# A change to a kernel

A Trainium2 kernel in raw Bass. Each change is traced through the code before it is run; then its result is given, and at the end why.

## The inputs

From the reference program:

~~~python
D_MODEL = 1024
BATCH = 1
SEQ = 512
DEPTH = 1
POOL_WINDOWS = (2, 4, 8, 16)
POOL_GROUPS = len(POOL_WINDOWS)
POOL_WIDTH = D_MODEL
POOL_GROUP = POOL_WIDTH // POOL_GROUPS
SGU_CHUNK = 128
SGU_WIDTH = D_MODEL
SGU_HEADS = 8
SGU_HEAD_DIM = SGU_WIDTH // SGU_HEADS
N_BRANCHES = 2
IN_WIDTH = POOL_WIDTH + 2 * SGU_WIDTH + N_BRANCHES * D_MODEL
D_FF = 2816
CONV_WIDTH = 3
PLE_DIM = 256
EPS = 1e-6
DEPTH_2 = 2
N_MIXERS = 2
A_HEADS = 16
A_KV_HEADS = 2
A_HEAD_DIM = 64
WINDOW = 128
BLOCK = 128
NUM_BUCKETS = 32
MAX_DISTANCE = 128
B_HEADS = 16
Q_LORA = 256
KV_LORA = 128
QK_NOPE = 64
QK_ROPE = 32
V_DIM = 64
ROPE_BASE = 10000.0
NEG = -1e30
N_A_LAYERS = (DEPTH_2 + 1) // 2
N_B_LAYERS = DEPTH_2 // 2
A_IN_COLS = (A_HEADS + 2 * A_KV_HEADS) * A_HEAD_DIM
B_IN_COLS = Q_LORA + KV_LORA + QK_ROPE
_drawn_inputs = setup_inputs
def setup_inputs(seed=0):
    out = dict(first_inputs(seed))
    for name, value in second_inputs(seed + 1).items():
        if name != "x":
            out[name + "_2"] = value
    return out
def setup_inputs(seed=0):
    import zlib
    import numpy as np
    out = dict(_drawn_inputs(seed))
    spreads = {}
    factors = {'sgu_norm': 8.0,
     'b_spatial': 3.188,
     'conv_b': 3.411,
     'ple_norm': 6.614,
     'a_q_gain_2': 6.822,
     'a_k_gain_2': 6.367,
     'a_sinks_2': 3.137,
     'b_q_norm_2': 8.0,
     'b_kv_norm_2': 5.158,
     'b_q_gain_2': 8.0,
     'b_k_gain_2': 7.998}
    for name, (base, spread) in spreads.items():
        noise = np.random.default_rng([zlib.crc32(name.encode()), seed]).standard_normal(out[name].shape)
        drawn = base * np.exp(spread * noise) if base else spread * noise
        out[name] = __import__('jax').numpy.asarray(drawn.astype(out[name].dtype))
    for name, factor in factors.items():
        out[name] = (out[name] * factor).astype(out[name].dtype)
    return out
~~~

## The kernel

This version passes the check below. Parts that the changes do not touch are left out, as marked.

~~~python
import math
from contextlib import ExitStack
import numpy as np
import concourse.bass as bass
from concourse import mybir
F32 = mybir.dt.float32
F32R = mybir.dt.float32r
BF16 = mybir.dt.bfloat16
I32 = mybir.dt.int32
ALU = mybir.AluOpType
ACT = mybir.ActivationFunctionType
AX = mybir.AxisListType
T, D, DFF = 512, 1024, 2816
EPS = 1e-6
# ... lines 15 to 26 left out
        self.events, self.vacant, self.latest, self.final = {}, {}, {}, False
    def at(self, name):
        if name in self.events:
            return self.events[name]
        assert not self.final, name
        return None, 0
# ... lines 33 to 40 left out
    def up(self, *names, free=None):
        self.n += self.step
        event = (self.sem, self.n)
        if not self.table.final:
            for name in names:
                assert name not in self.table.events, name
                self.table.events[name] = event
            for name in free if isinstance(free, list) else [free] if free else []:
                self.table.vacant.setdefault(name, []).append(event)
        self.table.latest[self.engine] = event
        return self.sem, self.step
# ... lines 52 to 54 left out
    def wait_ge(self, sem, value):
        if value and self.known.get(sem.name, 0) < value:
            self.known[sem.name] = value
            self.e.wait_ge(sem, value)
# ... lines 59 to 65 left out
        self.slots, self.home, self.before = list(slots), home, before
        self.holder, self.i = [None] * len(slots), -1
    def take(self, name):
        assert name not in self.home, name
        self.i = (self.i + 1) % len(self.slots)
        self.home[name], self.before[name] = self.slots[self.i], self.holder[self.i]
        self.holder[self.i] = name
        return name
    def part(self, k):
        other = Ring(self.slots[-k:], self.home, self.before)
        other.holder = self.holder[-k:]
        self.slots, self.holder, self.i = self.slots[:-k], self.holder[:-k], -1
        return other
# ... lines 79 to 90 left out
    def square(src, k, c0, w=256):
# ... lines 92 to 95 left out
        for h, (c0, n) in enumerate(THIRDS):
# ... lines 97 to 134 left out
        tiles.append(("bg", i, [(0, 2, 384, a["b_w_uq_2"][0][:, 384 * i:384 * i + 384]),
                                (768, 1, 512, a["b_w_ukv_2"][0][:, 512 * i:512 * i + 512])]))
# ... lines 137 to 142 left out
def order(tiles):
    steps, home, before = [], {}, {}
    banks, tmps = Ring(range(8), home, before), Ring(range(3), home, before)
# ... lines 146 to 149 left out
    def do(*step):
        steps.append(step)
# ... lines 152 to 159 left out
    def next_tile(name, i, ahead=2):
        n = now["use"]
        assert tiles[n][0:2] == (name, i), (tiles[n][0:2], name, i)
        now["use"] += 1
        while now["split"] <= min(n + ahead, NW - 1):
            split()
            load()
        return n
# ... lines 168 to 178 left out
    def dense(names, n, K, src, vi=0, base=0, kw=0, scaled=False, wide=False, ring=None):
        ready = hkeys() if src == "H" else pkeys()
# ... lines 181 to 191 left out
    def scale(names):
# ... lines 193 to 227 left out
    def norm_begin_twice(nver, R):
# ... lines 229 to 238 left out
        def third():
# ... lines 240 to 253 left out
        for h, (c0, n) in enumerate(THIRDS):
# ... lines 255 to 505 left out
def out_partial(name, src, bases, keys, ring, next_tile, norm_step, add_x, do, after=None, sums=None, late=8):
    units = [(j, c) for j in range(4) for c in range(8)]
    held = {}
    def run(n):
        for j, c in units[:n]:
            base = bases[j % len(bases)]
            if c == 0:
                held[j] = next_tile(name, j, 1)
            b = ring.take((name, j, c))
            do("dense", b, held[j], 0, 2, src, keys(), base, c)
            norm_step()
            add_x(c, b, 1.0)
            if j == 3:
                if after:
                    after(c)
                if c < late:
                    sums(c)
            if c == 7:
                do("used", held[j])
        del units[:n]
    return run
def attend_a_order(steps, banks, tmps, next_tile, norm_step, hkeys, pv, xv, h_new, h_pair, stats, add_x, do, dense):
# ... lines 528 to 547 left out
            do("used", tile[g])
# ... lines 549 to 569 left out
    def attended(c):
        q = 8 + c % 4
        pv[q] += 1
        do("pair", q, pv[q], "bank", ("a_o", c), ("a_v", 2 * c + 1), ("ao", (c - 4) // 2, 7) if c > 3 else None)
# ... lines 574 to 585 left out
    scored, turned, summed = banks.part(2), banks.part(2), banks.part(1)
    LT, LV, LO = 2, 3, 7
    out_units = out_partial("ao", "P", [8, 10], lambda: [("p", q, pv[q]) for q in range(16)], banks, next_tile,
                            norm_step, add_x, do, lambda c: h_pair(c, "ffn_norm2_2", 0), lambda c: stats(c, "s1"))
    for i in range(16 + LV):
# ... lines 591 to 609 left out
        if i >= LV:
            values(i - LV)
# ... lines 612 to 614 left out
        if i >= LV and (i - LV) % 2:
            attended((i - LV) // 2)
        if i >= LO:
            out_units(2)
        if i == 11:
            h_new("s1")
    for ring in (scored, turned, summed, products[0]):
        banks.join(ring)
# ... lines 623 to 631 stand in the diff
    latent(2, n)
    banks.take(("b_kr",))
# ... lines 634 to 657 stand in the diff
        if (u, g % 2) == (1, 1):
# ... lines 659 to 668 stand in the diff
        if c % 4 == 0:
            tile["out"] = next_tile("bo", (i, c // 4), 1)
        b = ("bo", i, c)
        banks.take(b)
        do("b_out", b, tile["out"], i, c)
        add_x(c, b, 1.0)
        if i:
            h_pair(c, "ffn_norm2_2", 8)
# ... lines 677 to 731 stand in the diff
    h_new("s3")
    for ring in (scored, turned, summed):
        banks.join(ring)
    tmps.join(third)
# ... lines 736 to 741 left out
def build(nc, a, out, ctx):
# ... lines 743 to 746 left out
    at, maybe = table.at, table.maybe
# ... lines 748 to 751 left out
    steps, home, before = order(tiles)
# ... lines 753 to 762 left out
    ident, ones = sb("ident", [128, 128]), sb("ones", [128, 128])
# ... lines 764 to 771 left out
    sm = sb("sm", [128, 320])
    ropt = sb("ropt", [128, 8, 64])
    smi = sb("smi", [128, 4], I32)
    nt = sb("nt", [128, 32])
# ... lines 776 to 778 left out
    gq_a, gk_a, gq_b, gk_b = sm[:, 5:6], sm[:, 6:7], sm[:, 7:8], sm[:, 8:9]
    lo = sm[:, 9:10]
    mhalf, most = sm[:, 11:12], sm[:, 12:13]
# ... lines 782 to 785 left out
    rs4 = sm[:, 132:136]
    kr2 = sm[:, 136:140]
    mneg, sums, small = sm[:, 160:192], sm[:, 192:224], sm[:, 224:320]
    BS = nc.dram_tensor("bias_scratch", (16, 4, 128, 256), F32, kind="Internal").ap()
    PS = nc.dram_tensor("pos_scratch", (T + 128,), I32, kind="Internal").ap()
    bank_full = signal("pe", "s_bank_full")
    w_hi, pair_hi, act_out = signal("act", "s_w_hi"), signal("act", "s_pair_hi"), signal("act", "s_act_out")
    w_lo, pair_lo, dve_out = signal("dve", "s_w_lo"), signal("dve", "s_pair_lo"), signal("dve", "s_dve_out")
    x_new = signal("dve", "s_x_new")
    w_lo_pool, pool_out = signal("pool", "s_w_lo_pool"), signal("pool", "s_pool_out")
    landed = {n: signal("dma", "d_" + n, 16) for n in (
        "x0", "x1", "par", "sm", "pos", "pos2", "rb", "ws", "p", "fill", "bw", "out", "bias0", "bias1", "raw0", "raw1")}
    def f(ap):
        return ap.bitcast(F32)
    def bank(name):
        return BANK[home[name]][:, :]
    def tmp(name):
        return TMP[:, home[name], 16:528]
# ... lines 804 to 844 left out
    SEG = [(0, 128), (128, 384), (384, 640), (640, 896)]
# ... lines 846 to 858 left out
    v_scale, v_shift, y_scale = pkf[:, 0:16], pkf[:, 16:32], pkf[:, 32:48]
    lat, lat2, rs4sq = pkf[:, 48:56], pkf[:, 56:64], pkf[:, 64:68]
    fac = [pkf[:, 112 + 16 * x:128 + 16 * x] for x in range(2)]
    ss, ny_v, ny_y = ([pkf[:, z + 16 * x:z + 16 + 16 * x] for x in range(2)] for z in (144, 208, 240))
    nmax = [pkf[:, 72 + 4 * x:76 + 4 * x] for x in range(2)]
    qts = [x.rearrange("p (n h d) -> p n h d", n=4, h=2) for x in (mflat(0, 3)[:, 0:768], mflat(0, 3)[:, 768:1536])]
    kts = [x.rearrange("p (n h d) -> p n h d", n=4, h=2) for x in (mflat(3, 6)[:, 0:768], mflat(3, 6)[:, 768:1536])]
    QK = [[(Hh[:, 4 + 2 * x + e, :], Hl[:, 4 + 2 * x + e, :]) for e in range(2)] for x in range(2)]
    PT = [[[pflat(W, 1536 + 1280 * y + z0, 1536 + 1280 * y + z1) for W in (Ph, Pl)]
# ... lines 868 to 877 left out
    sc_b = 96 ** -0.5
# ... lines 879 to 891 left out
    def pe_program(pe):
        mm, turn = pe.e.matmul, pe.e.transpose
# ... lines 894 to 897 left out
        def vacant(name):
            for event in vacated(name):
                pe.wait_ge(*event)
            return bank(name)
        def four(o, src, part=128):
            for n in range(4):
                last = turn(o[0:part, 128 * n:128 * n + 128], src(n), ident[:, :])
            return last
# ... lines 906 to 913 left out
        for kind, *s in steps:
# ... lines 915 to 945 left out
            elif kind == "dense_wide":
                names, n, vi, K, src, keys, base, c0 = s
# ... lines 948 to 1052 left out
            elif kind == "a_k_turn":
# ... lines 1054 to 1056 left out
                four(o, lambda n: kd[:, n, g, :, :].rearrange("p u d -> p (u d)")).then_inc(*bank_full.up(("a_kt", g)))
            elif kind == "a_q_turn":
# ... lines 1059 to 1061 left out
                four(o, lambda n: qt[:, n, 128 * hp:128 * hp + 128]).then_inc(*bank_full.up(("a_qt", g, hp)))
            elif kind == "a_scores":
# ... lines 1064 to 1069 left out
                for m in range(2):
# ... lines 1071 to 1075 left out
                    ins.then_inc(*bank_full.up(("a_s", h, m)))
            elif kind == "a_turns":
# ... lines 1078 to 1084 left out
                ins.then_inc(*bank_full.up(("a_t", h, m)))
            elif kind == "a_values":
# ... lines 1087 to 1098 left out
                ins.then_inc(*bank_full.up(("a_v", h)))
            elif kind == "b_latent":
# ... lines 1101 to 1104 left out
                cc = slice(0, 128) if i == 2 else slice(128 * i, 128 * i + 128)
# ... lines 1106 to 1108 left out
                ins.then_inc(*bank_full.up(("b_c", i)))
            elif kind == "b_kr":
                n, keys = s
                wh, wl = weights(n, 0)
                o = vacant(("b_kr",))
                for k in range(8):
                    pe.wait_ge(*at(keys[k]))
                    ins = mm3(o[0:32, :], wh[:, k, 128:160], wl[:, k, 128:160], Hh[:, k, :], Hl[:, k, :], k == 0, k == 7)
# ... lines 1117 to 1129 stand in the diff
                o = vacant(("b_krt",))
                pe.wait_ge(*at("b_kr_raw"))
                for n in range(4):
                    ins = turn(o[:, 32 * n:32 * n + 32], tmp(("t_kr",))[0:32, 128 * n:128 * n + 128], ident[0:32, 0:32])
                ins.then_inc(*bank_full.up(("b_krt",), free=("t_kr",)))
            elif kind == "b_unit":
# ... lines 1136 to 1140 left out
                    ins = project(o, weights(n, 0), 192 * x, 192, (2 * half, 2 * half + 1), 256, 2, (Ph, Pl),
                                  [("b_cT", 0), ("b_cT", 1)])
                else:
                    ins = project(o, weights(n, 1), 256 * x, 256, (2 * half, 2 * half + 1), 256, 1,
# ... lines 1145 to 1158 stand in the diff
                o = vacant(("b_s", h, part))
                pe.wait_ge(*at(("b_qT", h)))
                pe.wait_ge(*at(("b_kT", h)))
                for n, z in PARTS_B[part]:
                    L, qs = 128 * (n + 1), slice(128 * n, 128 * n + 128)
                    mm(o[:, z:z + L], ql[0:96, qs], kh[0:96, 0:L], start=True, stop=False)
                    mm(o[:, z:z + L], qh[0:96, qs], kl[0:96, 0:L], start=False, stop=False)
                    ins = mm(o[:, z:z + L], qh[0:96, qs], kh[0:96, 0:L], start=False, stop=True)
                ins.then_inc(*bank_full.up(("b_s", h, part)))
            elif kind == "b_turns":
                h, part = s
                E = EB[h % 3]
                o = vacant(("b_t", h, part))
                pe.wait_ge(*at(("b_scaled", h)))
                for i, (j, n) in enumerate(TURNED_B[part]):
                    ins = turn(o[:, 128 * i:128 * i + 128], E[n][:, 128 * j:128 * j + 128], ident[:, :])
                ins.then_inc(*bank_full.up(("b_t", h, part), free=[("t_e", 2), ("t_e", 3)] if (h, part) == (14, 2) else ()))
            elif kind == "b_values":
# ... lines 1177 to 1191 left out
                ins.then_inc(*bank_full.up(("b_v", h)))
            elif kind == "b_out":
# ... lines 1194 to 1202 left out
                ins.then_inc(*bank_full.up(b))
    def act_program(act):
        run = act.e.activation
        def vacant(name):
            for event in vacated(name):
                act.wait_ge(*event)
            return tmp(name)
# ... lines 1210 to 1212 left out
        for kind, *s in steps:
            if kind == "mark":
                table.alias((s[0], "act"), "act")
            elif kind == "split":
                n, _ = s
                for i, (x, y) in enumerate(halves(n)):
                    act.wait_ge(*at(("raw", n)))
                    if n > 2:
                        act.wait_ge(*at(("used", n - 3)))
# ... lines 1222 to 1289 left out
            elif kind == "v":
# ... lines 1291 to 1294 left out
                for q in range(2):
                    ins = run(vv[:, 256 * q:256 * q + 256], o[:, 256 * q:256 * q + 256], ACT.Gelu,
                              scale=rs4[:, 2 * half + q:2 * half + q + 1])
# ... lines 1298 to 1363 left out
            elif kind == "a_kv":
# ... lines 1365 to 1369 left out
                act.wait_ge(*at(("rs4", "a")))
# ... lines 1371 to 1376 left out
                ins.then_inc(*pair_hi.up(("a_v_hi", half)))
            elif kind == "a_q_out":
# ... lines 1379 to 1382 left out
                run(sq, o, ACT.Square, scale=rs4[:, b:b + 1]).then_inc(*act_out.up(("a_qsq", g, b)))
                if g:
                    act.wait_ge(*at(("a_qt", g - 1, 1)))
                run(qt[:, b, :], o, ACT.Copy, scale=rs4[:, b:b + 1]).then_inc(
                    *act_out.up(("a_q", g, b), free=("aq", g, b)))
            elif kind == "a_k_turn":
                g, = s
                act.wait_ge(*at(("a_kt", g)))
                run(Ph[:, g, :], bank(("a_kt", g)), ACT.Copy, scale=gk_a8).then_inc(*pair_hi.up(("a_kT_hi", g)))
            elif kind == "a_q_turn":
# ... lines 1393 to 1397 left out
                run(QT[c % 4][0], bank(("a_qt", g, hp)), ACT.Copy, scale=gq_a).then_inc(*pair_hi.up(("a_qT_hi", c)))
            elif kind == "a_exp":
# ... lines 1400 to 1405 left out
                run(es, nm, ACT.Exp, bias=sinkc[:, h:h + 1]).then_inc(*act_out.up(("a_exp", h)))
            elif kind == "a_pt":
# ... lines 1408 to 1412 left out
                run(Ph[:, q, 0:w], bank(("a_t", h, m))[:, 0:w], ACT.Copy).then_inc(*pair_hi.up(("a_pt_hi", h, m)))
            elif kind == "b_begin":
                all_gone(("norm", "b"))
            elif kind == "b_latent":
                i, _, _ = s
                g = gain("b_q_norm_2", i) if i < 2 else gain("b_kv_norm_2", 0)
                sq = vacant(("t_bc", i))
                act.wait_ge(*at(("b_c", i)))
                run(Ph[:, i, :], bank(("b_c", i)), ACT.Copy, scale=g).then_inc(*pair_hi.up(("b_cT_hi", i)))
                run(sq, bank(("b_c", i)), ACT.Square).then_inc(*act_out.up(("b_csq", i)))
            elif kind == "b_kr":
# ... lines 1424 to 1429 stand in the diff
                for n in range(4):
                    ins = run(kr[:, n, :], bank(("b_krt",))[:, 32 * n:32 * n + 32], ACT.Copy, scale=rs4[:, n:n + 1])
                ins.then_inc(*act_out.up("b_krn", free=("b_krt",)))
            elif kind == "b_unit":
                g, u, _ = s
                x, half = g % 2, u % 2
                tb = slice(2 * half, 2 * half + 2)
                o, t = bank(("b_u", g, u)), vacant(("t_bu", g, u))
                act.wait_ge(*at(("b_u", g, u)))
                if u < 2:
# ... lines 1440 to 1442 left out
                    if g > 1:
                        act.wait_ge(*at(("b_kt", 2 * g - 3)))
                    run(qts[x][:, tb, :, :].rearrange("p n h d -> p n (h d)"), src, ACT.Copy).then_inc(
                        *act_out.up(("b_uqk", g, u), free=("b_u", g, u)))
                else:
                    b4 = o.rearrange("p (n h d) -> p n h d", n=2, h=2)
                    run(t[:, 0:256].rearrange("p (m d) -> p m d", m=4), o.rearrange("p (m d) -> p m d", m=4)[:, :, 0:64],
                        ACT.Square).then_inc(*act_out.up(("b_usq", g, u)))
# ... lines 1451 to 1457 stand in the diff
                        n = 2 * half + q
                        dst = vB[g % 4][0][:, n, :].rearrange("p (h d) -> p h d", d=64)[:, 0:3:2, :]
# ... lines 1460 to 1473 stand in the diff
                if h > 3:
                    act.wait_ge(*at(("b_rsum", h - 4)))
                for part in (1, 2) if late else (0,):
                    act.wait_ge(*at(("b_max", h, part)))
                    for n, z in PARTS_B[part]:
                        ins = run(E[n], E[n], ACT.Exp, bias=nmax[h % 2][:, n:n + 1], scale=-1.0,
                                  accum_out=sums[:, y + n:y + n + 1])
                    ins.then_inc(*act_out.up(("b_exp", h, part)))
            elif kind == "b_pt_hi":
                h, part = s
                w = 128 * len(TURNED_B[part])
                act.wait_ge(*at(("b_t", h, part)))
                if h > 1:
                    act.wait_ge(*at(("b_v", h - 2)))
                run(PT[h % 2][part][0], bank(("b_t", h, part))[:, 0:w], ACT.Copy).then_inc(
                    *pair_hi.up(("b_pT_hi", h, part)))
            elif kind == "b_attended":
                c, = s
                act.wait_ge(*at(("b_v", 2 * c + 1)))
                run(OB[c][0], bank(("b_o", c)), ACT.Copy).then_inc(*pair_hi.up(("hb_hi", c)))
    def dve_program(dve):
        tt, ts, stt, copy, reduce = (dve.e.tensor_tensor, dve.e.tensor_scalar, dve.e.scalar_tensor_tensor,
                                     dve.e.tensor_copy, dve.e.tensor_reduce)
        rsqrts = []
        def vacant(name):
            for event in vacated(name):
                dve.wait_ge(*event)
            return tmp(name)
# ... lines 1502 to 1504 left out
        def rsqrt(dst, src, n, name, free=None):
# ... lines 1506 to 1509 left out
            ts(v, src, 1.0 / n, EPS, ALU.mult, ALU.add).then_inc(*dve_out.up((name, "mean"), free=free))
            root(dst, name)
        def root(dst, name):
            w = dst.shape[1]
            v, u = nt[:, 0:w], nt[:, 16:16 + w]
            dve.wait_ge(*at((name, "mean")))
            ts(u.bitcast(I32), v.bitcast(I32), 1, None, ALU.logical_shift_right).then_inc(*dve_out.up((name, "half")))
            dve.wait_ge(*at((name, "half")))
            ts(dst.bitcast(I32), u.bitcast(I32), -1.0, float(0x5F3759DF), ALU.mult, ALU.add).then_inc(
                *dve_out.up((name, 0)))
            for i in range(3):
                dve.wait_ge(*at((name, i)))
                tt(u, dst, dst, ALU.mult).then_inc(*dve_out.up((name, i, "y2")))
                dve.wait_ge(*at((name, i, "y2")))
                stt(u, u, -0.5, v, ALU.mult, ALU.mult).then_inc(*dve_out.up((name, i, "vy2")))
                dve.wait_ge(*at((name, i, "vy2")))
                stt(dst, u, 1.5, dst, ALU.add, ALU.mult).then_inc(*dve_out.up(name if i == 2 else (name, i + 1)))
# ... lines 1527 to 1531 left out
        def low_of(name, q, ver, src, hi, free):
            dve.wait_ge(*at(hi))
            tt(Pl[:, q, :], src, f(Ph[:, q, :]), ALU.subtract).then_inc(*pair_lo.up(("p", q, ver), free=free))
        for kind, *s in steps:
# ... lines 1536 to 1771 left out
            elif kind == "trig":
                TWO_PI = 2 * math.pi
                c1 = float(np.float32(6.28125))
# ... lines 1775 to 1854 left out
            elif kind == "a_q_norm":
# ... lines 1856 to 1861 left out
                tt(qv, qv, rq.unsqueeze(2).broadcast_to([128, 16, 64]), ALU.mult).then_inc(*dve_out.up(("a_qn", g)))
            elif kind == "a_k_turn":
                g, = s
                dve.wait_ge(*at(("a_kT_hi", g)))
                stt(Pl[:, g, :], bank(("a_kt", g)), gk_a8, f(Ph[:, g, :]), ALU.mult, ALU.subtract).then_inc(
                    *pair_lo.up(("a_kT", g), free=("a_kt", g)))
            elif kind == "a_q_turn":
# ... lines 1869 to 1872 left out
                stt(ql, bank(("a_qt", g, hp)), gq_a, f(qh), ALU.mult, ALU.subtract).then_inc(
                    *pair_lo.up(("a_qT", c), free=("a_qt", g, hp)))
            elif kind == "a_soft":
# ... lines 1876 to 1878 left out
                for m in range(2):
# ... lines 1880 to 1884 left out
                    for n in (2 * m, 2 * m + 1):
                        z0, z1 = SEG[n]
                        c0 = SEG[2 * m][0]
# ... lines 1888 to 1891 left out
                ts(nm, mx, -1.0, None, ALU.mult).then_inc(*dve_out.up(("a_nmax", h)))
            elif kind == "a_norm":
# ... lines 1894 to 1897 left out
                tt(sums_, sums_, es, ALU.add).then_inc(*dve_out.up(("a_sum", h)))
                dve.wait_ge(*at(("a_sum", h)))
                dve.e.reciprocal(sums_, sums_).then_inc(*dve_out.up(("a_rsum", h)))
            elif kind == "a_pt":
# ... lines 1902 to 1904 left out
                tt(Pl[:, q, 0:w], bank(("a_t", h, m))[:, 0:w], f(Ph[:, q, 0:w]), ALU.subtract).then_inc(
                    *pair_lo.up(("p", q, ver), free=("a_t", h, m)))
            elif kind == "b_begin":
                all_gone(("norm", "b"))
            elif kind == "b_latent":
# ... lines 1910 to 1913 left out
                stt(Pl[:, i, :], bank(("b_c", i)), g, f(Ph[:, i, :]), ALU.mult, ALU.subtract).then_inc(
                    *pair_lo.up(("b_cT", i), free=("b_c", i)))
            elif kind == "b_kr_turn":
                dve.wait_ge(*at("b_krn"))
                dve.wait_ge(*at("rotations"))
                tt(kr_t0, kr, kr, ALU.mult).then_inc(*dve_out.up("b_krsq"))
# ... lines 1920 to 1925 stand in the diff
                tt(kr_t1[:, :, 16:32], kr[:, :, 0:16], s_[:, :, 16:32], ALU.mult).then_inc(*dve_out.up("b_kr_products"))
# ... lines 1927 to 1958 stand in the diff
                at0 = 8 * (u // 2) + 4 * half
                src = tmp(("t_bu", g, u))[:, 0:384 if u < 2 else 256].rearrange("p (m d) -> p m d", m=4)
                dve.wait_ge(*at(("b_usq", g, u)))
                if g > 1:
                    dve.wait_ge(*at(("b_F", g - 2)))
                reduce(ss[g % 2][:, at0:at0 + 4], src, AX.X, ALU.add).then_inc(
                    *dve_out.up(("b_uss", g, u), free=("t_bu", g, u)))
                if u > 1:
                    b4 = bank(("b_u", g, u)).rearrange("p (n h d) -> p n h d", n=2, h=2)
                    dve.wait_ge(*at(("b_v_hi", g, u)))
                    for q in range(2):
                        n = 2 * half + q
                        hi, lo_ = (W[:, n, :].rearrange("p (h d) -> p h d", d=64)[:, 0:3:2, :] for W in vB[g % 4])
# ... lines 1972 to 1983 stand in the diff
                dve.wait_ge(*at(("b_F", h // 2)))
                dve.wait_ge(*at(("b_s", h, part)))
                if h > 1:
                    dve.wait_ge(*at(("b_exp", h - 2, 2)))
                if h > 2:
                    dve.wait_ge(*at(("b_t", h - 3, 2)))
                if h == 2:
                    for n in (3, 2):
                        for event in vacated(("t_e", n)):
                            dve.wait_ge(*event)
                for n, z in PARTS_B[part]:
                    L, i = 128 * (n + 1), 2 * n + h % 2
                    ins = dve.e.tensor_tensor_reduce(E[n], bank(("b_s", h, part))[:, z:z + L], maskb[:, 512 - L:512],
                                                     F[:, i:i + 1], most, ALU.add, ALU.min, nm[:, n:n + 1])
                ins.then_inc(*dve_out.up(("b_max", h, part), free=("b_s", h, part)))
            elif kind == "b_pt_lo":
                h, part = s
                w = 128 * len(TURNED_B[part])
                hi, lo_ = PT[h % 2][part]
                dve.wait_ge(*at(("b_pT_hi", h, part)))
                tt(lo_, bank(("b_t", h, part))[:, 0:w], f(hi), ALU.subtract).then_inc(
                    *pair_lo.up(("b_pT", h, part), free=("b_t", h, part)))
            elif kind == "b_sum":
                h, = s
                y = 4 * (h % 4)
                dve.wait_ge(*at(("b_exp", h, 2)))
                dve.e.reciprocal(sums[:, y:y + 4], sums[:, y:y + 4]).then_inc(*dve_out.up(("b_rsum", h)))
            elif kind == "b_attended":
                c, = s
                dve.wait_ge(*at(("hb_hi", c)))
                tt(OB[c][1], bank(("b_o", c)), f(OB[c][0]), ALU.subtract).then_inc(
                    *pair_lo.up(("hb", c), free=("b_o", c)))
    def pool_program(pool):
        memset, select, tt = pool.e.memset, pool.e.affine_select, pool.e.tensor_tensor
        for kind, *s in steps:
            if kind == "mark":
                table.alias((s[0], "pool"), "pool")
            elif kind == "consts":
                memset(ident[:, :], 0.0).then_inc(*pool_out.up("ident0"))
# ... lines 2023 to 2031 left out
                memset(maskb[:, :], 0.0).then_inc(*pool_out.up("maskb0"))
# ... lines 2033 to 2038 left out
                memset(TMP[:, :, 0:16], 0.0).then_inc(*pool_out.up("const"))
            elif kind == "split":
                n, low = s
                if low == "pool":
                    for i, (x, y) in enumerate(halves(n)):
                        pool.wait_ge(*at(("w_hi", n, i)))
                        pool.wait_ge(*at(("used", n - 3)))
                        tt(Wl[:, n % 3, x:y], RAW[:, n % 2, x:y], f(Wh[:, n % 3, x:y]), ALU.subtract).then_inc(
                            *w_lo_pool.up(*([("w_lo", n)] if i else [])))
            elif kind == "stats":
                nv, c, _ = s
                if c:
                    pool.wait_ge(*at(("sq_in", nv, c)))
                    pool.wait_ge(*at(("sq", nv, c - 1)))
                    tt(SQ, SQ, tmp(("t_sq", nv, c)), ALU.add).then_inc(
                        *pool_out.up(("sq", nv, c), free=("t_sq", nv, c)))
            elif kind == "stats2":
                c, _ = s
                if c:
                    pool.wait_ge(*at(("sq2_in", c)))
                    pool.wait_ge(*at(("sq2", c - 1)))
                    tt(SQ2, SQ2, tmp(("t_sq2", c)), ALU.add).then_inc(*pool_out.up(("sq2", c), free=("t_sq2", c)))
            elif kind == "v_norm":
                pool.wait_ge(*at("ws_landed"))
                select(out=wsp, in_=wsp, compare_op=ALU.is_ge, fill=0.0, base=0, pattern=[[0, 8], [-1, 128]],
                       channel_multiplier=1).then_inc(*pool_out.up("ws_masked"))
            elif kind == "bias_consts":
# ... lines 2066 to 2070 left out
                ins.then_inc(*pool_out.up("bounds"))
                memset(rb2[:, 16:32], 0.0).then_inc(*pool_out.up("rb_zero"))
            elif kind == "a_begin":
# ... lines 2074 to 2078 left out
                ins.then_inc(*pool_out.up("a_pad"))
            elif kind == "a_norm":
# ... lines 2081 to 2086 left out
                tt(v, v, rs[:, 1:4].unsqueeze(2).broadcast_to([128, 3, 256]), ALU.mult).then_inc(
                    *pool_out.up(("a_scaled", h)))
            elif kind == "b_begin":
# ... lines 2090 to 2094 left out
                ins.then_inc(*pool_out.up("b_pad"))
            elif kind == "b_rotate":
                g, = s
                q = qts[g % 2]
                t0 = pki[:, 128:384].bitcast(F32).rearrange("p (n h d) -> p n h d", n=4, h=2)
                t1, t2 = (x.rearrange("p (n h d) -> p n h d", n=4, h=2) for x in (krt[:, :], M[:, 7, 384:512]))
                c_, s_ = (table_of(0, i).unsqueeze(2).broadcast_to([128, 4, 2, 32]) for i in range(2))
                pool.wait_ge(*at("b_krot"))
                if g:
                    pool.wait_ge(*at(("b_rot", g - 1)))
# ... lines 2105 to 2107 left out
                tt(t1, q[:, :, :, 80:96], s_[:, :, :, 0:16], ALU.mult)
                tt(t2, q[:, :, :, 64:80], s_[:, :, :, 16:32], ALU.mult).then_inc(
                    *pool_out.up(("b_rot_products", g)))
                pool.wait_ge(*at(("b_rot_products", g)))
# ... lines 2112 to 2137 stand in the diff
                tt(kts[x][:, :, :, 64:96], krot.unsqueeze(2).broadcast_to([128, 4, 2, 32]),
                   rk_.unsqueeze(3).broadcast_to([128, 4, 2, 32]), ALU.mult)
                kf = kts[x].rearrange("p n h d -> p (n h) d")
                pool.wait_ge(*at(("b_uqk", g, 3)))
                tt(kf[:, :, 0:64], kf[:, :, 0:64], fk.unsqueeze(2).broadcast_to([128, 8, 64]), ALU.mult).then_inc(
                    *pool_out.up(("b_ks", g)))
            elif kind == "b_sum":
# ... lines 2145 to 2147 left out
                for n in range(4):
                    ins = tt(E[n], E[n], sums[:, y + n:y + n + 1].broadcast_to([128, 128 * (n + 1)]), ALU.mult)
                ins.then_inc(*pool_out.up(("b_scaled", h)))
    def out_m(i):
        return M[:, 2 * i:2 * i + 2, :].rearrange("p a b -> p (a b)").rearrange("p (n d) -> p n d", n=4)
    def sp_program(sp):
        dma = sp.e.dma_start
        pos = flat(a["positions_2"])
        for kind, *s in steps:
# ... lines 2157 to 2179 left out
            elif kind == "small_loads":
# ... lines 2181 to 2185 left out
                dma(smi[:, :], pos.rearrange("(n p) -> p n", p=128)).then_inc(*landed["sm"].up())
                dma(sinkc, a["a_sinks_2"].broadcast_to([128, 16])).then_inc(*landed["sm"].up())
                for name, d in (("a_q_gain_2", gq_a), ("a_k_gain_2", gk_a)):
                    gcol = flat(a[name]).rearrange("(n o) -> n o", o=1)
                    dma(d[0:64, :], gcol).then_inc(*landed["sm"].up())
                    dma(d[64:128, :], gcol).then_inc(*landed["sm"].up())
                for i, (name, d, row) in enumerate((("b_q_gain_2", gq_b, grow_q), ("b_k_gain_2", gk_b, grow_k))):
                    dma(d[0:64, :], flat(a[name]).rearrange("(n o) -> n o", o=1)[0:64, :]).then_inc(*landed["sm"].up())
                    dma(row, a[name][:, 64:96].broadcast_to([128, 32])).then_inc(
# ... lines 2195 to 2279 left out
~~~

## The check

Each version is built for the chip and then run in the instruction-level simulator with its race detector on. The run must end, and the outputs must be finite and agree with the reference within bounds. A version can fail by a data race, a semaphore race, a deadlock, NaN or inf, wrong values, a read of memory that it has not written, or a refusal by the build. The simulator fills memory that was never written with NaN and refuses most reads of bytes that still belong to an earlier tile. The race detector takes semaphore waits and drains, with what follows from them, as order. Queue order serves between TensorE's matmuls and transposes, except in the row-tile case below; on another engine it does not order a compute instruction's write after an earlier compute instruction's read, whatever the distance. It also counts as data races, when nothing orders them, two engines on one PSUM bank and 32-partition quadrant, reads included; two matmuls from different row tiles of one tiling mode into one bank and quadrant; and two Pool instructions in which different Q7 cores both read or both write the same 16 partitions, the cores being counted from each operand's start partition. A wait on an engine's compute instruction covers its earlier compute instructions. Most reads of SBUF or PSUM bytes last written under another tensor's name are refused, padding included.

## Change 1, to the kernel above

~~~diff
--- before.py
+++ after.py
@@ -623,9 +623,10 @@
     out_units(32)
 def attend_b_order(banks, tmps, next_tile, norm_step, hkeys, h_new, h_pair, stats, add_x, do):
     do("b_begin")
+    third = tmps.part(2)
     def latent(i, n):
         banks.take(("b_c", i))
-        tmps.take(("t_bc", i))
+        (third if i < 2 else tmps).take(("t_bc", i))
         do("b_latent", i, n, hkeys())
         norm_step()
     n = next_tile("bkv", 0)
@@ -634,24 +635,17 @@
     tmps.take(("t_kr",))
     do("b_kr", n, hkeys())
     do("used", n)
-    banks.take(("b_ss",))
+    banks.take(("b_ss", 1))
     do("b_sumsq", 1)
+    do("b_factors", 1)
     n = next_tile("bq", 0)
     latent(0, n)
     banks.take(("b_krt",))
     do("b_kr_turn")
-    latent(1, n)
-    do("used", n)
-    do("b_sumsq", 0)
-    do("b_factors")
-    third = tmps.part(2)
-    for n in (3, 2):
-        third.take(("t_e", n))
-    scored, turned, summed = banks.part(3), banks.part(2), banks.part(1)
     tile = {}
     def unit(g, u):
         if (u, g % 2) == (2, 0):
-            tile[g // 2] = next_tile("bg", g // 2, 1)
+            tile[g // 2] = next_tile("bg", g // 2, 1 if g else 0)
         banks.take(("b_u", g, u))
         tmps.take(("t_bu", g, u))
         do("b_unit", g, u, tile[g // 2])
@@ -659,10 +653,9 @@
             do("used", tile[g // 2])
     def rotate(g):
         do("b_rotate", g)
-    def head_qk(h):
-        for name in ("b_qt", "b_kt"):
-            banks.take((name, h))
-        do("b_qk", h)
+    def head_qk(h, e):
+        banks.take((("b_qt", "b_kt")[e], h))
+        do("b_qk", h, e)
     def attended(c):
         do("b_attended", c)
     def out_unit(i, c):
@@ -677,55 +670,75 @@
             stats(c, "s3")
         if c % 4 == 3:
             do("used", tile["out"])
-    for g in range(2):
-        for u in (2, 3, 0, 1):
-            unit(g, u)
-        rotate(g)
-        do("b_norm", g)
-        do("b_scale", g)
-    head_qk(0)
+    for u in (2, 3):
+        unit(0, u)
+    do("b_norm", 0, 8, 16)
+    do("b_scale", 0)
+    latent(1, n)
+    do("used", n)
+    for u in (2, 3):
+        unit(1, u)
+    do("b_norm", 1, 8, 16)
+    banks.take(("b_ss", 0))
+    do("b_sumsq", 0)
+    do("b_factors", 0)
+    for u in (0, 1):
+        unit(0, u)
+    rotate(0)
+    do("b_norm", 0, 0, 8)
+    head_qk(0, 1)
+    for u in (0, 1):
+        unit(1, u)
+    head_qk(0, 0)
+    do("b_scale", 1)
+    rotate(1)
+    do("b_norm", 1, 0, 8)
+    for n in (3, 2):
+        third.take(("t_e", n))
+    scored, turned, summed = banks.part(3), banks.part(2), banks.part(1)
     LT, LV, LO = 2, 3, 11
     for i in range(16 + LV):
-        t = i - LT
+        t, v = i - LT, i - LV
         if 0 <= t < 16:
             for part in range(2):
                 turned.take(("b_t", t, part))
                 do("b_turns", t, part)
             do("b_pt_hi", t, 0)
             do("b_pt_hi", t, 1)
-        if i < 16:
-            for part in range(3):
-                scored.take(("b_s", i, part))
-                do("b_scores", i, part)
-            do("b_exp", i, 0)
-            if i < 15:
-                head_qk(i + 1)
-        if i >= LV:
-            v = i - LV
+            do("b_pt_lo", t, 0)
+        for part in range(3) if i < 16 else ():
+            scored.take(("b_s", i, part))
+            do("b_scores", i, part)
+            if part == 0:
+                do("b_exp", i, 0)
+                if 0 <= t:
+                    do("b_pt_lo", t, 1)
+        if t in (14, 15):
+            do("b_pt_lo", t, 1)
+        if i < 15:
+            for e in range(2):
+                head_qk(i + 1, e)
+        if 0 <= t < 16:
+            turned.take(("b_t", t, 2))
+            do("b_turns", t, 2)
+            do("b_pt_hi", t, 2)
+            do("b_pt_lo", t, 2)
+        if v >= 0:
             if v % 2 == 0:
                 summed.take(("b_o", v // 2))
             do("b_values", v)
         if i < 16:
             do("b_exp", i, 1)
-        if 0 <= t < 16:
-            do("b_pt_lo", t, 0)
-            do("b_pt_lo", t, 1)
-        if i < 16:
             do("b_sum", i)
         if i < 12:
             g = i // 2 + 2
             for u in (0, 1) if i % 2 else (2, 3):
                 unit(g, u)
-        if 0 <= t < 16:
-            turned.take(("b_t", t, 2))
-            do("b_turns", t, 2)
-            do("b_pt_hi", t, 2)
-            do("b_pt_lo", t, 2)
-        if i >= LV and (i - LV) % 2:
-            attended((i - LV) // 2)
+        if v >= 0 and v % 2:
+            attended(v // 2)
         if i < 12 and i % 2:
             rotate(g)
-            do("b_norm", g)
+            do("b_norm", g, 0, 16)
             do("b_scale", g)
         if i >= LO:
             out_unit(0, i - LO)
@@ -1117,13 +1130,13 @@
                 ins.then_inc(*bank_full.up(("b_kr",)))
             elif kind == "b_sumsq":
                 e, = s
-                o = vacant(("b_ss",))
+                o = vacant(("b_ss", e))
                 rows = (2,) if e else (0, 1)
                 for i in rows:
                     pe.wait_ge(*at(("b_csq", i)))
                 for n in range(4):
                     for i in rows:
-                        ins = mm(o[:, 4 * e + n:4 * e + n + 1], tmp(("t_bc", i))[:, 128 * n:128 * n + 128], ones[:, 0:1],
+                        ins = mm(o[:, n:n + 1], tmp(("t_bc", i))[:, 128 * n:128 * n + 128], ones[:, 0:1],
                                  start=i == rows[0], stop=i == rows[-1])
                 ins.then_inc(*bank_full.up(("b_sumsq", e), free=[("t_bc", i) for i in rows]))
             elif kind == "b_kr_turn":
@@ -1145,14 +1158,12 @@
                                   (Ph[:, 2:3, :], Pl[:, 2:3, :]), [("b_cT", 2)])
                 ins.then_inc(*bank_full.up(("b_u", g, u)))
             elif kind == "b_qk":
-                h, = s
+                h, e = s
                 x, hl = (h // 2) % 2, h % 2
-                pe.wait_ge(*at(("b_rot", h // 2)))
-                o = vacant(("b_qt", h))
-                four(o, lambda n: qts[x][:, n, hl, :], 96).then_inc(*bank_full.up(("b_qt", h)))
-                pe.wait_ge(*at(("b_ks", h // 2)))
-                o = vacant(("b_kt", h))
-                four(o, lambda n: kts[x][:, n, hl, :], 96).then_inc(*bank_full.up(("b_kt", h)))
+                src, ready, name = ((qts, "b_rot", "b_qt"), (kts, "b_ks", "b_kt"))[e]
+                pe.wait_ge(*at((ready, h // 2)))
+                o = vacant((name, h))
+                four(o, lambda n: src[x][:, n, hl, :], 96).then_inc(*bank_full.up((name, h)))
             elif kind == "b_scores":
                 h, part = s
                 (qh, ql), (kh, kl) = QK[h % 2]
@@ -1424,6 +1435,7 @@
                 t = vacant(("t_kr",))
                 act.wait_ge(*at(("b_kr",)))
                 run(t[0:32, :], bank(("b_kr",))[0:32, :], ACT.Copy).then_inc(*act_out.up("b_kr_raw", free=("b_kr",)))
+                run(sm[:, 13:14], mhalf, ACT.Exp)
             elif kind == "b_kr_turn":
                 act.wait_ge(*at(("b_krt",)))
                 act.wait_ge(*at(("rs4", "b")))
@@ -1451,7 +1463,7 @@
                     if g > 1:
                         act.wait_ge(*at(("b_kt", 2 * g - 3)))
                     run(kts[x][:, tb, :, 0:64], b4[:, :, :, 0:64], ACT.Copy).then_inc(*act_out.up(("b_uqk", g, u)))
-                    act.wait_ge(*at("b_lat"))
+                    act.wait_ge(*at(("b_lat", 1)))
                     if g > 3:
                         act.wait_ge(*at(("b_v", 2 * g - 7)))
                     for q in range(2):
@@ -1460,14 +1472,14 @@
                         ins = run(dst, b4[:, q, :, 64:128], ACT.Copy, scale=lat[:, 4 + n:5 + n])
                     ins.then_inc(*pair_hi.up(("b_v_hi", g, u)))
             elif kind == "b_qk":
-                h, = s
-                for e, (name, g) in enumerate((("b_qt", gq_b), ("b_kt", gk_b))):
-                    act.wait_ge(*at((name, h)))
-                    act.wait_ge(*at("small"))
-                    if h > 1:
-                        act.wait_ge(*at(("b_s", h - 2, 2)))
-                    run(QK[h % 2][e][0][0:96, :], bank((name, h))[0:96, :], ACT.Copy, scale=g[0:96, :]).then_inc(
-                        *pair_hi.up((name + "_hi", h)))
+                h, e = s
+                name, g = (("b_qt", gq_b), ("b_kt", gk_b))[e]
+                act.wait_ge(*at((name, h)))
+                act.wait_ge(*at("small"))
+                if h > 1:
+                    act.wait_ge(*at(("b_s", h - 2, 2)))
+                run(QK[h % 2][e][0][0:96, :], bank((name, h))[0:96, :], ACT.Copy, scale=g[0:96, :]).then_inc(
+                    *pair_hi.up((name + "_hi", h)))
             elif kind == "b_exp":
                 h, late = s
                 y, E = 4 * (h % 4), EB[h % 3]
@@ -1920,6 +1932,8 @@
                 dve.wait_ge(*at("b_krsq"))
                 reduce(kr2, kr_t0, AX.X, ALU.add).then_inc(*dve_out.up("b_kr2"))
                 dve.wait_ge(*at("b_kr2"))
+                ts(v_shift[:, 8:16].rearrange("p (n h) -> p n h", h=2), kr2.unsqueeze(2).broadcast_to([128, 4, 2]), 1.0 / 96,
+                   EPS, ALU.mult, ALU.add).then_inc(*dve_out.up("b_shift_k"))
                 c_, s_ = table_of(1, 0), table_of(1, 1)
                 tt(kr_t0, kr, c_, ALU.mult)
                 tt(kr_t1[:, :, 0:16], kr[:, :, 16:32], s_[:, :, 0:16], ALU.mult)
@@ -1927,32 +1941,33 @@
                 dve.wait_ge(*at("b_kr_products"))
                 tt(krot, kr_t0, kr_t1, ALU.add).then_inc(*dve_out.up("b_krot"))
             elif kind == "b_factors":
-                o = bank(("b_ss",))[:, 0:8].rearrange("p (e n) -> p e n", e=2)
+                e, = s
+                cols, both = slice(4 * e, 4 * e + 4), slice(8 * e, 8 * e + 8)
                 def twice(x):
                     return x.unsqueeze(2).broadcast_to([128, x.shape[1], 2])
                 def pairs(x):
                     return x.rearrange("p (n h) -> p n h", h=2)
-                tt(rs4sq, rs4, rs4, ALU.mult).then_inc(*dve_out.up("b_rs4sq"))
-                dve.wait_ge(*at("b_rs4sq"))
-                dve.wait_ge(*at(("b_sumsq", 1)))
-                dve.wait_ge(*at(("b_sumsq", 0)))
-                tt(lat2.rearrange("p (e n) -> p e n", e=2), o, rs4sq.unsqueeze(1).broadcast_to([128, 2, 4]),
-                   ALU.mult).then_inc(*dve_out.up("b_lat_ss", free=("b_ss",)))
-                dve.wait_ge(*at("b_lat_ss"))
-                ts(nt[:, 0:4], lat2[:, 0:4], 1.0 / 256, EPS, ALU.mult, ALU.add)
-                ts(nt[:, 4:8], lat2[:, 4:8], 1.0 / 128, EPS, ALU.mult, ALU.add).then_inc(*dve_out.up(("b_lat_r", "mean")))
-                root(lat, "b_lat_r")
-                dve.wait_ge(*at("b_lat_r"))
-                tt(lat.rearrange("p (e n) -> p e n", e=2), lat.rearrange("p (e n) -> p e n", e=2),
-                   rs4.unsqueeze(1).broadcast_to([128, 2, 4]), ALU.mult).then_inc(*dve_out.up("b_lat"))
-                dve.wait_ge(*at("b_lat"))
-                tt(lat2, lat, lat, ALU.mult).then_inc(*dve_out.up("b_lat2"))
-                dve.wait_ge(*at("b_lat2"))
-                ts(pairs(v_scale), twice(lat2), 1.0 / 96, None, ALU.mult)
-                dve.e.memset(v_shift[:, 0:8], EPS)
-                ts(pairs(v_shift[:, 8:16]), twice(kr2), 1.0 / 96, EPS, ALU.mult, ALU.add)
-                ts(pairs(y_scale[:, 0:8]), twice(lat[:, 0:4]), -sc_b, None, ALU.mult)
-                copy(pairs(y_scale[:, 8:16]), twice(lat[:, 4:8])).then_inc(*dve_out.up("b_factors"))
+                if e:
+                    dve.wait_ge(*at(("rs4", "b")))
+                    tt(rs4sq, rs4, rs4, ALU.mult).then_inc(*dve_out.up("b_rs4sq"))
+                    dve.wait_ge(*at("b_rs4sq"))
+                else:
+                    dve.e.memset(v_shift[:, 0:8], EPS)
+                dve.wait_ge(*at(("b_sumsq", e)))
+                tt(lat2[:, cols], bank(("b_ss", e))[:, 0:4], rs4sq, ALU.mult).then_inc(
+                    *dve_out.up(("b_lat_ss", e), free=("b_ss", e)))
+                dve.wait_ge(*at(("b_lat_ss", e)))
+                ts(nt[:, 0:4], lat2[:, cols], 1.0 / (128 if e else 256), EPS, ALU.mult, ALU.add).then_inc(
+                    *dve_out.up((("b_lat_r", e), "mean")))
+                root(lat[:, cols], ("b_lat_r", e))
+                dve.wait_ge(*at(("b_lat_r", e)))
+                tt(lat[:, cols], lat[:, cols], rs4, ALU.mult).then_inc(*dve_out.up(("b_lat", e)))
+                dve.wait_ge(*at(("b_lat", e)))
+                tt(lat2[:, cols], lat[:, cols], lat[:, cols], ALU.mult).then_inc(*dve_out.up(("b_lat2", e)))
+                dve.wait_ge(*at(("b_lat2", e)))
+                ts(pairs(v_scale[:, both]), twice(lat2[:, cols]), 1.0 / 96, None, ALU.mult)
+                ts(pairs(y_scale[:, both]), twice(lat[:, cols]), 1.0 if e else -sc_b, None, ALU.mult).then_inc(
+                    *dve_out.up(("b_factors", e)))
             elif kind == "b_unit":
                 g, u, _ = s
                 half = u % 2
@@ -1972,12 +1987,12 @@
                         ins = stt(lo_, b4[:, q, :, 64:128], lat[:, 4 + n:5 + n], f(hi), ALU.mult, ALU.subtract)
                     ins.then_inc(*pair_lo.up(("b_v_lo", g, u), free=("b_u", g, u)))
             elif kind == "b_qk":
-                h, = s
-                for e, (name, done, g) in enumerate((("b_qt", "b_qT", gq_b), ("b_kt", "b_kT", gk_b))):
-                    hi, lo_ = QK[h % 2][e]
-                    dve.wait_ge(*at((name + "_hi", h)))
-                    stt(lo_[0:96, :], bank((name, h))[0:96, :], g[0:96, :], f(hi[0:96, :]), ALU.mult, ALU.subtract).then_inc(
-                        *pair_lo.up((done, h), free=(name, h)))
+                h, e = s
+                name, done, g = (("b_qt", "b_qT", gq_b), ("b_kt", "b_kT", gk_b))[e]
+                hi, lo_ = QK[h % 2][e]
+                dve.wait_ge(*at((name + "_hi", h)))
+                stt(lo_[0:96, :], bank((name, h))[0:96, :], g[0:96, :], f(hi[0:96, :]), ALU.mult, ALU.subtract).then_inc(
+                    *pair_lo.up((done, h), free=(name, h)))
             elif kind == "b_scores":
                 h, part = s
                 F, nm, E = fac[(h // 2) % 2], nmax[h % 2], EB[h % 3]
@@ -2112,26 +2127,32 @@
                 tt(q[:, :, :, 64:80], t0[:, :, :, 0:16], t1, ALU.add)
                 tt(q[:, :, :, 80:96], t0[:, :, :, 16:32], t2, ALU.add).then_inc(*pool_out.up(("b_rot", g)))
             elif kind == "b_norm":
-                g, = s
-                x = g % 2
-                pool.wait_ge(*at("b_factors"))
-                pool.wait_ge(*at(("b_uss", g, 1)))
+                g, c0, c1 = s
+                v, y = ny_v[g % 2][:, c0:c1], ny_y[g % 2][:, c0:c1]
+                if c1 == 16:
+                    pool.wait_ge(*at(("b_factors", 1)))
+                    pool.wait_ge(*at("b_shift_k"))
+                    pool.wait_ge(*at(("b_uss", g, 3)))
+                if c0 == 0:
+                    pool.wait_ge(*at(("b_factors", 0)))
+                    pool.wait_ge(*at(("b_uss", g, 1)))
                 if g > 1:
                     pool.wait_ge(*at(("b_max", 2 * g - 3, 2)))
                     pool.wait_ge(*at(("b_ks", g - 2)))
-                tt(ny_v[x], ss[x], v_scale, ALU.mult).then_inc(*pool_out.up(("b_y", g, "scaled")))
-                pool.wait_ge(*at(("b_y", g, "scaled")))
-                tt(ny_v[x], ny_v[x], v_shift, ALU.add).then_inc(*pool_out.up(("b_y", g, "mean")))
-                pool.wait_ge(*at(("b_y", g, "mean")))
-                tt(ny_y[x], ny_v[x], mhalf.broadcast_to([128, 16]), ALU.pow).then_inc(*pool_out.up(("b_y", g)))
-                pool.wait_ge(*at(("b_y", g)))
-                tt(fac[x], ny_y[x], y_scale, ALU.mult).then_inc(*pool_out.up(("b_F", g)))
+                tt(v, ss[g % 2][:, c0:c1], v_scale[:, c0:c1], ALU.mult).then_inc(*pool_out.up(("b_y", g, c0, "scaled")))
+                pool.wait_ge(*at(("b_y", g, c0, "scaled")))
+                tt(v, v, v_shift[:, c0:c1], ALU.add).then_inc(*pool_out.up(("b_y", g, c0, "mean")))
+                pool.wait_ge(*at(("b_y", g, c0, "mean")))
+                tt(y, v, mhalf.broadcast_to([128, c1 - c0]), ALU.pow).then_inc(*pool_out.up(("b_y", g, c0)))
+                pool.wait_ge(*at(("b_y", g, c0)))
+                tt(fac[g % 2][:, c0:c1], y, y_scale[:, c0:c1], ALU.mult).then_inc(
+                    *pool_out.up(*([("b_Fk", g)] if c1 == 16 else []), *([("b_F", g)] if c0 == 0 else [])))
             elif kind == "b_scale":
                 g, = s
                 x = g % 2
                 rk_ = ny_y[x][:, 8:16].rearrange("p (n h) -> p n h", n=4)
                 fk = fac[x][:, 8:16]
-                pool.wait_ge(*at(("b_F", g)))
+                pool.wait_ge(*at(("b_Fk", g)))
                 pool.wait_ge(*at("b_krot"))
                 if g > 1:
                     pool.wait_ge(*at(("b_kt", 2 * g - 3)))
~~~

### Trace

1. Hunks in order.
 - `attend_b_order` head: `third = tmps.part(2)` moves ahead of the latents, `t_bc` 0 and 1 use it, and `b_ss` becomes two banks.
 - `b_factors` is split by e, and the first two head pairs' units, norms, scales and rotations are interleaved with the latents.
 - `head_qk(h, e)` becomes one transpose per step.
 - The main loop moves `b_pt_lo`, `b_turns(t, 2)` and `b_values`.
 - PE `b_sumsq` writes columns 0:4 of its own bank. PE, ACT and DVE `b_qk` take e.
 - ACT `b_kr` gains an Exp of `mhalf` into `sm[:, 13:14]`. ACT units wait on `("b_lat", 1)`.
 - DVE `b_kr_turn` writes `v_shift[:, 8:16]`, and `b_factors` works by halves.
 - Pool `b_norm` works on columns c0:c1, and `b_scale` waits on `b_Fk`.

2. TMP slots. `tmps` keeps slot 0 and `third` holds slots 1 and 2. `t_bc` 0 takes slot 1 and `t_bc` 1 slot 2, then `t_e` 3 takes slot 1 and `t_e` 2 slot 2, the same homes `third` gave them before. DVE at h == 2 waits on `vacated(("t_e", n))`, the free event of `b_sumsq` 0. The E homes are unmoved.

3. Does one slot hang? In slot 0, `t_kr` follows `t_bc` 2, so ACT in `b_kr` waits for PE `("b_sumsq", 1)`, a later step. PE gets there through `b_kr` (H keys and a bank) and then `("b_csq", 2)`, which ACT issued in `b_latent`. Neither needs `b_kr_raw`; the first PE wait on that is in `b_kr_turn`. `t_bu` (0, 2) then waits for `b_krt`, and each later `t_bu` for the previous `b_uss`. No cycle among the printed lines.

4. Banks. Leaving out any take inside `norm_step`, the takes are c2, kr, ss1, c0, krt, u02, u03, c1, then u12 over c2, u13 over kr, ss0 over ss1, u00 over c0, u01 over krt, kt0 over u02, u10 over u03, u11 over c1, qt0 over u12. Each old holder is freed in an earlier step: c2 by `b_cT`, ss1 by `("b_lat_ss", 1)`, krt by `b_krn`, u02 by `b_v_lo`. The later `part(3)`, `part(2)`, `part(1)` carry their holders along.

5. Weights. `bkv` asks for splits up to n0+2, and `bq` up to n0+3, whose slot is the one `bkv` has already released. `bg` with ahead 0 adds none. `bq` stays unreleased until `latent(1, n)`, and the next split, n0+4, comes only with `bg` 1 at g = 2. `n` is not rebound before `latent(1, n)`.

6. Units 02 and 03 now write `vB[0]` and `kts[0]` while PE still has to read all of H for `latent(1)`. Could `vB` lie in H? Its definition is left out. The units write blocks 0 and 2 of each row, and Pool's `b_pad` in `b_begin` comes before every latent in both versions, which suggests those buffers lie outside H. `QK` is in H rows 4 to 7, but ACT writes it after `("b_kt", 0)`, a PE event later than `latent(1)`. `kts` is in M.

7. `b_factors` 1 on DVE. It waits on `("rs4", "b")` after only one `norm_step`, where ACT's `b_kr_turn` waited after two. If the second step produced rs4 on DVE, this would hang. The lines of `norm_step` are left out, so this remains open. The old code had no explicit rs4 wait here because `b_krn` carried it; the new wait replaces that one.

8. Factor chain, e = 1: rs4sq, wait; lat2[4:8], wait; `nt[:, 0:4]`, `(("b_lat_r", 1), "mean")`, which is exactly what `root` builds from its name; lat, wait; times rs4, wait; lat2, wait; v_scale and y_scale 8:16. For e = 0 the columns are 0:4 and 0:8, divisor 256, factor -sc_b. The first rewrite of nt follows the wait on `("b_lat_ss", e)`, so earlier DVE reads are complete. rs4sq was waited on in e = 1. The memset of `v_shift[:, 0:8]` precedes the event `("b_factors", 0)`. `b_shift_k` fills 8:16 after `b_kr2`. The values match the old ones.

9. Sum of squares. The columns are n in separate banks; for e = 0 each n runs rows 0 then 1 before the next n. `start` clears only written bits, as the Trainium skill's PSUM page says, so finished columns keep their data. DVE reads 0:4 after the event.

10. Pool norm. (0, 8, 16) waits for `b_factors` 1, `b_shift_k` and `b_uss` (0, 3), whose reduces fill ss 8:16, and signals `b_Fk`. (0, 0, 8) waits for `b_factors` 0 and `b_uss` (0, 1) and signals `b_F`. DVE scores read `F[:, 2n + h % 2]`, columns 0:8, after `b_F`. For g >= 2 one event carries both names. `ss` is rewritten at g = 2 after `("b_F", 0)`, a Pool event later than `b_Fk` 0. `b_scale` reads 8:16 of `ny_y` and `fac`, both covered by `b_Fk`; their rewrites wait for `b_ks` g-2.

11. Head transposes. Only h = 0 runs kt before qt. The guard for rewriting qts and kts at g = 2 is `("b_kt", 1)`, issued after qt0, kt0 and qt1, so it covers all four.

12. Exp preload. Output column 13 lies beside `most`, column 12; lines 782 to 785 are left out, so another owner cannot be excluded. `mhalf` comes from earlier setup, and ACT has since followed Pool's `a_scaled` through PE's turns. If that setup preceded `a_scaled`, the read is ordered. exp of -0.5, the value that `mhalf` holds, is finite, and nothing printed reads column 13.

13. Loop, i = 0: three scores, exp, qk 1, exp, sum, units (2, 2) and (2, 3). At i = 5: t = 3, v = 2. `b_turns` (3, 0) and (3, 1) use two banks, and (3, 2) reuses that of (3, 0), whose `b_pt_lo` came before it. ACT `b_pt_hi` (3) waits `("b_v", 1)` from i = 4. `b_scores` 5 waits `("b_t", 2, 2)`, also i = 4. Units (4, 2) and (4, 3) come at i = 4 and wait `("b_v", 1)`, issued just before them as v = 1.

14. Last trips. For t = 0 to 13 `b_pt_lo(t, 1)` is in the score loop; for t = 14, 15 the separate `if` issues it before `b_turns(t, 2)`. At i = 18 only values 15 remain. Each part is emitted once. `("t_e", n)` is freed at (14, 2), the last TMP reader of E. `b_norm` at i = 11 waits `("b_max", 11, 2)`, already issued.

15. Weighing. No printed line gives a fault. The riskiest new access is the early write of the unit outputs during `latent(1)`; early padding makes H an unlikely home, and `("b_kt", 0)` orders QK. What remains is the unseen producer of rs4, where a hang would be met first, and the owner of sm column 13. A pass is the forecast.

Verdict before the run: it passes the check (chance of passing: 77 in 100).

### Result

The version passed the check. It also gave the right result on a Trainium2 chip.

## Why change 1 passed

A near version failed with a data race:

~~~text
RaceCondition: Single-core race (core 0)
READ(sm) without proper synchronization with prior op WRITE(sm) which is DVE instruction #1799, but this READ is only synchronized with DVE instructions through #1798.
Prior Instruction I-20911 : DVE TensorScalarPtr wait:S[s_dve_out]>=875 out=[dt.float32@sm_set+132:[[320, 128], [1, 4]]] in=[dt.float32@nt_set+16:[[32, 128], [1, 4]], 1.5, dt.float32@sm_set+132:[[320, 128], [1, 4]]] op0=AluOpType.add reverse0=False op1=AluOpType.mult reverse1=False apply_transpose=False is_tensor_scalar_addr=False is_scalar_tensor_tensor=True is_tensor_tensor_scan=False negate_second_output=False  update:S[s_dve_out]++1
[cut]
~~~

From that version to this one:

~~~diff
--- before.py
+++ after.py
@@ -624,7 +624,8 @@
 def attend_b_order(banks, tmps, next_tile, norm_step, hkeys, h_new, h_pair, stats, add_x, do):
     do("b_begin")
+    third = tmps.part(2)
     def latent(i, n):
         banks.take(("b_c", i))
-        tmps.take(("t_bc", i))
+        (third if i < 2 else tmps).take(("t_bc", i))
         do("b_latent", i, n, hkeys())
         norm_step()
@@ -693,5 +694,4 @@
     rotate(1)
     do("b_norm", 1, 0, 8)
-    third = tmps.part(2)
     for n in (3, 2):
         third.take(("t_e", n))
@@ -1949,4 +1949,5 @@
                     return x.rearrange("p (n h) -> p n h", h=2)
                 if e:
+                    dve.wait_ge(*at(("rs4", "b")))
                     tt(rs4sq, rs4, rs4, ALU.mult).then_inc(*dve_out.up("b_rs4sq"))
                     dve.wait_ge(*at("b_rs4sq"))
~~~

The fragile place is `tt(rs4sq, rs4, rs4, ALU.mult)`. In the old kernel `b_factors` came after `b_kr_turn`. There DVE waited for `b_krn`, and ACT had waited for `("rs4", "b")` before raising it. The change puts `do("b_factors", 1)` ahead of `b_kr_turn`, so that carried order is gone. `dve.wait_ge(*at(("rs4", "b")))` under `if e:` restores it.

The near version lacks this wait. Its message names a DVE write at `sm_set+132`, four columns wide, which is `rs4 = sm[:, 132:136]`. With the immediate 1.5 and ops add then multiply, it is the last `stt` of `root`. The READ, likely `tt(rs4sq, rs4, rs4, ALU.mult)`, is covered only through #1798, one short of the write #1799. The message does not print the reader.

The rule comes from the message and agrees with the Trainium skill's VectorE page: DVE queue order does not make a read after a write on the same engine safe. The write was issued before the read, so the new wait is met and nothing hangs. The shift of `third` also differs between the versions, but it concerns TMP slots, not `sm`.

The trace in hindsight. The forecast was right. Step 7 decided it: `b_krn` carried the order and the new wait replaces it. The result closes its doubt about a hang.

Step 13 is false in "three scores, exp": `do("b_exp", i, 0)` stands under `if part == 0`, so it follows the first score part and precedes the other two. Step 14 is false in "At i = 18 only values 15 remain": `attended(7)` and `out_unit(0, 7)` are emitted as well. Steps 1 and 9 give `b_ss` two separate banks, but by step 4's own list `("b_ss", 0)` follows `("b_ss", 1)` in the same bank: these are two takes, kept apart by the free event of `("b_lat_ss", 1)`. None of this changes the verdict.

Step 4 set aside any takes in `norm_step`. Steps 6 (home of `vB`), 12 (owner of column 13) and 14 (home of E) rested on left-out lines. The pass settles them for the checker only as far as no fault arose. Step 15 called the early unit writes riskiest, whereas the near version broke at `rs4`.

To carry over. When a DVE step is moved ahead of the step whose wait carried an order through another engine, list each operand it reads and look for a direct wait on its writer, even when DVE wrote it.
